# A change to a kernel

A Trainium2 kernel in Tile for eight cores. Each change is traced through the code before it is run; then its result is given, and at the end why.

## The reference

~~~python
import math
import jax, jax.numpy as jnp
from jax import lax
import numpy as np
D_MODEL = 1024
BATCH = 1
SEQ = 2048
DEPTH = 1
MIX_WIDTH = D_MODEL
ATT_WIDTH = MIX_WIDTH // 2
CONV_WIDTH = MIX_WIDTH - ATT_WIDTH
ATT_HEADS = 4
ATT_DH = ATT_WIDTH // (2 * ATT_HEADS)
ATT_VH = 2 * ATT_DH
CONV_GROUPS = 8
CONV_K = 3
D_FF = ((8 * D_MODEL // 3 + 255) // 256) * 256
N_BUCKETS = 32
MAX_DISTANCE = 128
Q_BLOCK = 128
EPS = 1e-6
IN_WIDTH = 3 * ATT_WIDTH + 3 * CONV_WIDTH
kernel_name = 'hybrid_diffattn_shortconv_encoder'
def rms_norm(x, g):
    xf = x.astype(jnp.float32)
    y = xf * lax.rsqrt(jnp.mean(xf * xf, axis=-1, keepdims=True) + EPS)
    return (y * g.astype(jnp.float32)).astype(x.dtype)
def t5_bucket(rel):
    n_half = N_BUCKETS // 2
    max_exact = n_half // 2
    ret = jnp.where(rel > 0, n_half, 0).astype(jnp.int32)
    n = jnp.abs(rel).astype(jnp.int32)
    nf = jnp.maximum(n, 1).astype(jnp.float32)
    large = max_exact + (jnp.log(nf / max_exact) / math.log(MAX_DISTANCE / max_exact)
                         * (n_half - max_exact)).astype(jnp.int32)
    large = jnp.minimum(large, n_half - 1)
    return ret + jnp.where(n < max_exact, n, large)
def lambda_init_fn(layer_idx):
    return 0.8 - 0.6 * math.exp(-0.3 * layer_idx)
def diff_attention(q, k, v, lam, rel_bias):
    B, S, _ = q.shape
    q = q.reshape(B, S, ATT_HEADS, 2, ATT_DH) * (ATT_DH ** -0.5)
    k = k.reshape(B, S, ATT_HEADS, 2, ATT_DH)
    v = v.reshape(B, S, ATT_HEADS, ATT_VH)
    n_blk = S // Q_BLOCK
    q_blocks = q.reshape(B, n_blk, Q_BLOCK, ATT_HEADS, 2, ATT_DH).transpose(1, 0, 2, 3, 4, 5)
    starts = jnp.arange(n_blk, dtype=jnp.int32) * Q_BLOCK
    k_pos = jnp.arange(S, dtype=jnp.int32)
    def block(args):
        q_blk, start = args
        q_pos = start + jnp.arange(Q_BLOCK, dtype=jnp.int32)
        bucket = t5_bucket(k_pos[None, :] - q_pos[:, None])
        bias = jnp.transpose(rel_bias[bucket], (2, 0, 1)).astype(jnp.float32)
        s = jnp.einsum('bqhcd,bkhcd->bhcqk', q_blk, k,
                       preferred_element_type=jnp.float32) + bias[None, :, None]
        p = jax.nn.softmax(s, axis=-1)
        a = p[:, :, 0] - lam * p[:, :, 1]
        return jnp.einsum('bhqk,bkhe->bqhe', a.astype(v.dtype), v)
    o = lax.map(block, (q_blocks, starts))
    return o.transpose(1, 0, 2, 3, 4).reshape(B, S, ATT_HEADS, ATT_VH)
def short_conv(u, w):
    up = jnp.pad(u, ((0, 0), (1, 1), (0, 0)))
    return up[:, :-2] * w[0] + up[:, 1:-1] * w[1] + up[:, 2:] * w[2]
def setup_float32(seed: int = 0) -> dict:
    key = jax.random.key(0)
    ks = jax.random.split(key, 20)
    f32 = jnp.float32
    nrm = lambda k, shape, scale: jax.random.normal(k, shape, f32) * scale
    return {
        'x': jax.random.normal(ks[0], (BATCH, SEQ, D_MODEL), f32),
        'norm_mix_g': 1.0 + nrm(ks[1], (DEPTH, D_MODEL), 0.02),
        'w_in': nrm(ks[2], (DEPTH, D_MODEL, IN_WIDTH), D_MODEL ** -0.5),
        'lambda_q1': nrm(ks[3], (DEPTH, ATT_DH), 0.1),
        'lambda_k1': nrm(ks[4], (DEPTH, ATT_DH), 0.1),
        'lambda_q2': nrm(ks[5], (DEPTH, ATT_DH), 0.1),
        'lambda_k2': nrm(ks[6], (DEPTH, ATT_DH), 0.1),
        'subln_g': 1.0 + nrm(ks[7], (DEPTH, ATT_VH), 0.02),
        'rel_bias': nrm(ks[8], (N_BUCKETS, ATT_HEADS), 0.5),
        'conv_w': nrm(ks[9], (DEPTH, CONV_K, CONV_WIDTH), CONV_K ** -0.5),
        'w_out': nrm(ks[10], (DEPTH, MIX_WIDTH, D_MODEL), MIX_WIDTH ** -0.5),
        'norm_ffn_g': 1.0 + nrm(ks[11], (DEPTH, D_MODEL), 0.02),
        'w_gate': nrm(ks[12], (DEPTH, D_MODEL, D_FF), D_MODEL ** -0.5),
        'w_up': nrm(ks[13], (DEPTH, D_MODEL, D_FF), D_MODEL ** -0.5),
        'w_down': nrm(ks[14], (DEPTH, D_FF, D_MODEL), D_FF ** -0.5),
        'final_g': 1.0 + nrm(ks[15], (D_MODEL,), 0.02),
    }
def reference_float32(x, norm_mix_g, w_in, lambda_q1, lambda_k1, lambda_q2, lambda_k2, subln_g,
              rel_bias, conv_w, w_out, norm_ffn_g, w_gate, w_up, w_down, final_g):
    B, S, _ = x.shape
    for l in range(DEPTH):
        u = rms_norm(x, norm_mix_g[l])
        proj = jnp.einsum('bsd,de->bse', u, w_in[l])
        q, k, v, bg, cg, hv = jnp.split(
            proj, np.cumsum([ATT_WIDTH, ATT_WIDTH, ATT_WIDTH, CONV_WIDTH, CONV_WIDTH]).tolist(), axis=-1)
        lam_init = lambda_init_fn(l)
        lam = (jnp.exp(jnp.sum(lambda_q1[l].astype(jnp.float32) * lambda_k1[l].astype(jnp.float32)))
               - jnp.exp(jnp.sum(lambda_q2[l].astype(jnp.float32) * lambda_k2[l].astype(jnp.float32)))
               + lam_init)
        att = diff_attention(q, k, v, lam, rel_bias)
        att = rms_norm(att, subln_g[l]) * (1.0 - lam_init)
        att = att.reshape(B, S, ATT_WIDTH)
        conv = bg * short_conv(cg * hv, conv_w[l])
        mixed = jnp.concatenate([att, conv.astype(att.dtype)], axis=-1)
        x = x + jnp.einsum('bse,ed->bsd', mixed, w_out[l])
        z = rms_norm(x, norm_ffn_g[l])
        hid = jax.nn.silu(jnp.einsum('bsd,df->bsf', z, w_gate[l])) * jnp.einsum('bsd,df->bsf', z, w_up[l])
        x = x + jnp.einsum('bsf,fd->bsd', hid, w_down[l])
    return rms_norm(x, final_g)
_drawn_inputs = setup_float32
def setup_float32(seed=0):
    import zlib
    import numpy as np
    out = dict(_drawn_inputs(seed))
    spreads = {}
    factors = {'lambda_q1': 4.691,
     'lambda_k1': 3.414,
     'lambda_q2': 8.0,
     'subln_g': 5.848,
     'norm_ffn_g': 4.87,
     'final_g': 2.859}
    for name, (base, spread) in spreads.items():
        noise = np.random.default_rng([zlib.crc32(name.encode()), seed]).standard_normal(out[name].shape)
        drawn = base * np.exp(spread * noise) if base else spread * noise
        out[name] = __import__('jax').numpy.asarray(drawn.astype(out[name].dtype))
    for name, factor in factors.items():
        out[name] = (out[name] * factor).astype(out[name].dtype)
    return out
def setup_inputs():
    return {k: jnp.asarray(v).astype(jnp.bfloat16) for k, v in setup_float32(0).items()}
def reference(**inputs):
    out = reference_float32(**{k: v.astype(jnp.float32) for k, v in inputs.items()})
    return jax.tree.map(lambda v: v.astype(jnp.bfloat16), out)
~~~

## The kernel

This version passes the check below. Lines that stand in the diff are not repeated here, as marked.

~~~python
# ... lines 1 to 4 stand in the diff
import concourse.tile as tile
from concourse import mybir
F32 = mybir.dt.float32
BF = mybir.dt.bfloat16
# ... lines 9 to 19 stand in the diff
    n_half, max_exact = 16, 8
    ret = np.where(rel > 0, n_half, 0).astype(np.int32)
    n = np.abs(rel).astype(np.int32)
    nf = np.maximum(n, 1).astype(np.float32)
    large = max_exact + (
        np.log(nf / np.float32(max_exact)) / np.float32(math.log(128 / max_exact)) * np.float32(n_half - max_exact)
    ).astype(np.int32)
    large = np.minimum(large, n_half - 1)
    return ret + np.where(n < max_exact, n, large)
def _tables():
# ... lines 30 to 42 stand in the diff
    out = outs[0][:]
    ins = {k: v[:] for k, v in ins.items()}
    onehot_np, per_core_np = _tables()
# ... lines 46 to 57 stand in the diff
        ps = st.enter_context(tc.psum_pool(name="ps", bufs=3))
# ... lines 59 to 78 stand in the diff
        nc.gpsimd.dma_start(out=vec[8:16, :], in_=ins["norm_ffn_g"][0].rearrange("(t p) -> t p", p=128))
        nc.gpsimd.dma_start(out=vec[16:28, :], in_=ins["conv_w"][0].rearrange("k (t p) -> (k t) p", p=128))
# ... lines 81 to 88 stand in the diff
            return t
        wi = w_in.rearrange("(t p) n -> p t n", p=128)
        w_k = load_w(wi[:, :, 512:1024])
# ... lines 92 to 98 stand in the diff
        nc.vector.memset(warm[:], 0.0)
# ... lines 100 to 121 stand in the diff
        msum = cp.tile([128, 2], F32, name="msum")
        def rstd_of(dst, a, b, p=128):
            m = wk.tile([128, 1], F32, name="m", tag="m", bufs=4)
            nc.vector.scalar_tensor_tensor(out=m[:p, :], in0=a, scalar=EPS, in1=b, op0=OP.add, op1=OP.add)
            nc.gpsimd.tensor_tensor(out=dst, in0=m[:p, :], in1=mhalf[:p, 0:1], op=OP.pow)
        def sq_act(src, acc_out, n=D):
            s_ = wk.tile([128, 512], BF, name="sqa", tag="sqa")
            nc.scalar.activation(s_[: src.shape[0], : src.shape[1]], src, ACT.Square, scale=n**-0.5, accum_out=acc_out)
        def sq_dve(src, acc_out, n=D):
            s_ = wk.tile([128, 512], BF, name="sqd", tag="sqd")
            nc.vector.scalar_tensor_tensor(
                out=s_[: src.shape[0], : src.shape[1]], in0=src, scalar=1.0 / n, in1=src, op0=OP.mult, op1=OP.mult,
                accum_out=acc_out,
            )
        ss = cp.tile([128, 3, 2], F32, name="ss")
        rstd = cp.tile([128, 4], F32, name="rstd")
        u = wk.tile([128, 2, D], BF, name="u", tag="P")
        uh = wk.tile([2, D], BF, name="uh", tag="oz")
        uT = ap.tile([128, 8, R + 2], BF, name="uT")
        gm = cp.tile([128, 32], F32, name="gm")
        def norm_sums(rt):
            sq_act(x_sb[:, rt, 0:512], ss[:, rt, 0:1])
            sq_dve(x_sb[:, rt, 512:1024], ss[:, rt, 1:2])
            rstd_of(rstd[:, rt : rt + 1], ss[:, rt, 0:1], ss[:, rt, 1:2])
        def norm_T(rt):
            nc.vector.tensor_scalar_mul(u[:, rt, :], x_sb[:, rt, :], rstd[:, rt : rt + 1])
            tp = ps.tile([128, 8, 128], BF, name="tp", tag="s")
            for t in range(8):
                nc.tensor.transpose(tp[:, t, :], u[:, rt, t * 128 : (t + 1) * 128], ident[:])
            return tp
        def norm_g(rt, tp):
            for a in (0, 4):
                nc.vector.tensor_tensor(
                    out=uT[:, a : a + 4, 1 + rt * 128 : 1 + (rt + 1) * 128],
                    in0=tp[:, a : a + 4, :],
                    in1=gm[:, a : a + 4].unsqueeze(2).to_broadcast([128, 4, 128]),
                    op=OP.mult,
                )
        vps = ps.tile([128, 32], BF, name="vps", tag="s")
        norm_sums(0)
        norm_sums(1)
        nc.tensor.transpose(vps[:, 0:8], vec[0:8, :], ident[0:8, 0:8])
        nc.vector.tensor_copy(out=gm[:, 0:8], in_=vps[:, 0:8])
        tps = [norm_T(0), norm_T(1)]
        norm_g(0, tps[0])
        norm_g(1, tps[1])
# ... lines 168 to 180 stand in the diff
                for t in range(8):
                    nc.tensor.matmul(
# ... lines 183 to 206 stand in the diff
                dma.ins, trigger.name,
                mybir.DependencyInfo(mybir.DependencyClass.Sync, mybir.DependencyReason.DATA), reason="behind the gather",
            )
        w_bg = wp.tile([128, 8, 512], BF, name="w", tag="w")
        gate(nc.sync.dma_start(out=w_bg[:], in_=wi[:, :, 1536:2048]))
        wo = w_out.rearrange("(t p) n -> p t n", p=128)
        w_o = [load_w(wo[:, :, i * 512 : (i + 1) * 512]) for i in range(2)]
        wgr = w_gate.rearrange("(t p) n -> p t n", p=128)
        wur = w_up.rearrange("(t p) n -> p t n", p=128)
        w_g, w_u = [], []
        for i in range(6):
            sl = slice(i * 512, min(DFF, (i + 1) * 512))
            w_g.append(load_w(wgr[:, :, sl]))
            w_u.append(load_w(wur[:, :, sl]))
        wdr = w_down.rearrange("(t p) n -> p t n", p=128)
        w_d = []
        for i in range(6):
            t = wp.tile([128, 4, D], BF, name="w", tag="w")
            n = min(4, NF - 4 * i)
            nc.sync.dma_start(out=t[:, :n, :], in_=wdr[:, 4 * i : 4 * i + n, :])
            w_d.append(t)
        tph = ps.tile([128, 8, 2], BF, name="tph", tag="s")
        for t in range(8):
            nc.tensor.transpose(tph[:, t, :], uh[:, t * 128 : (t + 1) * 128], ident[0:2, 0:2])
        for i, col in ((0, 0), (1, R + 1)):
            nc.vector.tensor_tensor(
                out=uT[:, :, col : col + 1], in0=tph[:, :, i : i + 1], in1=gm[:, 0:8].unsqueeze(2), op=OP.mult
            )
# ... lines 235 to 252 stand in the diff
        for ct in range(4):
            p_ = big()
            for half, w_ in ((0, w_cg), (1, w_hv)):
                for t in range(8):
                    nc.tensor.matmul(
                        p_[:, half, 0 : R + 2], w_[:, t, ct * 128 : (ct + 1) * 128], uT[:, t, :], start=t == 0, stop=t == 7
                    )
            cg = wk.tile([128, R + 2], F32, name="cg", tag="cg")
            g_ = wk.tile([128, R + 2], F32, name="g_", tag="g_")
            nc.scalar.copy(out=cg[:], in_=p_[:, 0, 0 : R + 2])
            nc.vector.tensor_mul(g_[:], cg[:], p_[:, 1, 0 : R + 2])
            nc.vector.tensor_scalar_mul(c4[:, ct, :], g_[:, 0:R], gm[:, 16 + ct : 17 + ct])
            for k in (1, 2):
                nc.vector.scalar_tensor_tensor(
# ... lines 267 to 294 stand in the diff
        nc.vector.tensor_mul(lp[:, 0, :], lam_v[:, 0, :], lam_v[:, 1, :])
        nc.vector.tensor_mul(lp[:, 1, :], lam_v[:, 2, :], lam_v[:, 3, :])
        nc.vector.tensor_reduce(out=ls[:], in_=lp[:], axis=AX.X, op=OP.add)
# ... lines 298 to 387 stand in the diff
                        )
                else:
# ... lines 390 to 453 stand in the diff
                    in0=tp[:, a : a + 4, :],
# ... lines 455 to 489 stand in the diff
            x2 = wk.tile([128, D], F32, name="x2", tag="x2")
            y = wk.tile([128, D], BF, name="y", tag="y")
            for n in range(2):
                sl = slice(n * 512, (n + 1) * 512)
                for f in range(NF):
                    nc.tensor.matmul(
                        p_[:, n, :], hid[:, f, rt * 128 : (rt + 1) * 128],
                        w_d[f // 4][:, f % 4, sl], start=f == 0, stop=f == NF - 1,
                    )
                nc.vector.tensor_tensor(out=x2[:, sl], in0=p_[:, n, :], in1=x1[:, rt, sl], op=OP.add)
                sq_act(x2[:, sl], ss[:, rt, n : n + 1])
                nc.vector.tensor_tensor(out=x2[:, sl], in0=x2[:, sl], in1=fg[:, sl], op=OP.mult)
            rstd_of(rstd[:, rt : rt + 1], ss[:, rt, 0:1], ss[:, rt, 1:2])
            nc.vector.tensor_scalar_mul(y[:, 0:512], x2[:, 0:512], rstd[:, rt : rt + 1])
            nc.scalar.mul(y[:, 512:1024], x2[:, 512:1024], rstd[:, rt : rt + 1])
            yall = wk.tile([128, 8, D], BF, name="yall", tag="yall")
            with tc.collective(replica_groups=[list(range(8))], shared_outs=[yall[:]], sems=1) as cc:
                inc = cc.remote_dma_broadcast_einops(yall[:], y[:], remote_sem=cc.sems[0], repeat="R p f -> S p R f")
                cc.wait_inc(cc.sems[0], inc, acquire=[yall[:]])
            nc.sync.dma_start(out=og[rt], in_=yall[:])
~~~

## The check

Each version is built for the chip and then run in the instruction-level simulator with its race detector on. The run must end, and the outputs must be finite and agree with the reference within bounds. A version can fail by a data race, a semaphore race, a deadlock, NaN or inf, wrong values, a read of memory that it has not written, or a refusal by the build. The simulator fills memory that was never written with NaN and refuses most reads of bytes that still belong to an earlier tile. Tile gives a tile its slot at its first write; tiles of one tag take their slots in the order in which the code first writes them, while other ready work may be reordered; a deadlock over slots is found when the kernel is built.

## Change 1, to the kernel above

~~~diff
--- before.py
+++ after.py
@@ -1,4 +1,5 @@
 import math
+from contextlib import ExitStack
 import numpy as np
 import ml_dtypes
 import concourse.bass as bass
@@ -9,11 +10,13 @@
 ACT = mybir.ActivationFunctionType
 OP = mybir.AluOpType
 AX = mybir.AxisListType
+ET = mybir.EngineType
 D, S, R = 1024, 2048, 256
 H, NF, DFF = 4, 22, 2816
 EPS = 1e-6
 VP = 130
-KVW = 1024 + 2 * H * VP
+VO, QO, CW = R, R + 2 * VP, 2 * R + 2 * VP
+EVERY = [list(range(8))]
 def input_shard_spec():
     return {}
 def _bucket(rel):
@@ -30,13 +33,15 @@
     onehot = np.zeros((32, 512), np.float32)
     m = np.arange(511)
     onehot[_bucket(255 - m), m] = 1.0
-    per_core = np.zeros((8, 128, 16), np.float32)
+    per_core = np.zeros((8, 128, 32), np.float32)
     for p in range(8):
-        per_core[p, :, :8] = (np.arange(8) < p)[None, :]
-        per_core[p, :, 8] = p > 0
-        per_core[p, :, 9] = p < 7
-        per_core[p, 0, 10] = p > 0
-        per_core[p, 1, 10] = p < 7
+        for a in range(2):
+            first = p // 4 * 4 + 2 * a
+            per_core[p, :, a * 8 : a * 8 + 8] = (np.arange(8) < first)[None, :]
+            per_core[p, :, 16 + a] = first > 0
+            per_core[p, :, 18 + a] = first + 2 < 8
+        per_core[p, 0, 20] = p > 0
+        per_core[p, 1, 20] = p < 7
     return onehot, per_core
 def kernel(tc, ins, outs):
     nc = tc.nc
@@ -46,12 +51,13 @@
     onehot_d = nc.inline_tensor(onehot_np.astype(ml_dtypes.bfloat16), name="onehot")
     core_d = nc.inline_tensor(per_core_np, name="percore")
     ident_d = nc.inline_tensor(np.eye(128, dtype=np.float32).astype(ml_dtypes.bfloat16), name="ident")
-    scratch = nc.dram_tensor("bias_rows", [128, H, 512], BF)
+    scratch = nc.dram_tensor("bias_rows", [128, 512], BF)
     x = ins["x"][0]
     w_in, w_out = ins["w_in"][0], ins["w_out"][0]
     w_gate, w_up, w_down = ins["w_gate"][0], ins["w_up"][0], ins["w_down"][0]
     pid = nc.partition_id()
-    from contextlib import ExitStack
+    head = pid % 4
+    base = (pid // 4) * 4
     with ExitStack() as st:
         cp = st.enter_context(tc.sbuf_pool(name="const", bufs=1))
         wp = st.enter_context(tc.sbuf_pool(name="wts", bufs=10))
@@ -59,20 +65,20 @@
         sa = ExitStack()
         ap = sa.enter_context(tc.sbuf_pool(name="attn", bufs=1))
         wk = sa.enter_context(tc.sbuf_pool(name="work", bufs=2))
-        st.enter_context(tc.manual_schedule(engines={mybir.EngineType.PE, mybir.EngineType.Activation, mybir.EngineType.DVE}))
+        st.enter_context(tc.manual_schedule(engines={ET.PE, ET.Activation, ET.DVE}))
         x_sb = cp.tile([128, 2, D], BF, name="x_sb")
-        xh = ap.tile([2, D], BF, name="xh")
-        core = cp.tile([128, 16], F32, name="core")
+        xh = wk.tile([2, D], BF, name="xh", tag="oz")
+        core = cp.tile([128, 32], F32, name="core")
         ident = cp.tile([128, 128], BF, name="ident")
         vec = ap.tile([32, 128], BF, name="vec")
-        relb = cp.tile([32, H], BF, name="relb")
-        far = cp.tile([128, 2, H], BF, name="far")
+        relb = cp.tile([32, 1], BF, name="relb")
+        far = cp.tile([128, 2], BF, name="far")
         onehot = ap.tile([32, 512], BF, name="onehot")
         lam_v = ap.tile([128, 4, 64], BF, name="lam_v")
         fg = cp.tile([128, D], BF, name="fg")
         for rt in range(2):
             nc.sync.dma_start(out=x_sb[:, rt, :], in_=x[bass.ds(pid * R + rt * 128, 128), :])
-        nc.scalar.dma_start(out=relb[:], in_=ins["rel_bias"])
+        nc.scalar.dma_start(out=relb[:], in_=ins["rel_bias"][:, bass.ds(head, 1)])
         nc.scalar.dma_start(out=onehot[:], in_=onehot_d[:])
         nc.scalar.dma_start(out=ident[:], in_=ident_d[:])
         nc.scalar.dma_start(out=vec[0:8, :], in_=ins["norm_mix_g"][0].rearrange("(t p) -> t p", p=128))
@@ -81,8 +87,8 @@
         nc.gpsimd.dma_start(out=vec[28:29, :], in_=ins["subln_g"])
         for i, n in enumerate(("lambda_q1", "lambda_k1", "lambda_q2", "lambda_k2")):
             nc.gpsimd.dma_start(out=lam_v[:, i, :], in_=ins[n].to_broadcast([128, 64]))
-        nc.gpsimd.dma_start(out=far[:, 0, :], in_=ins["rel_bias"][15:16, :].to_broadcast([128, H]))
-        nc.gpsimd.dma_start(out=far[:, 1, :], in_=ins["rel_bias"][31:32, :].to_broadcast([128, H]))
+        nc.gpsimd.dma_start(out=far[:, 0 : 1], in_=ins["rel_bias"][15:16, bass.ds(head, 1)].to_broadcast([128, 1]))
+        nc.gpsimd.dma_start(out=far[:, 1 : 2], in_=ins["rel_bias"][31:32, bass.ds(head, 1)].to_broadcast([128, 1]))
         def load_w(src):
             t = wp.tile([128, 8, 512], BF, name="w", tag="w")
             nc.sync.dma_start(out=t[:, :, : src.shape[-1]], in_=src)
@@ -92,7 +98,7 @@
         nc.sync.dma_start(out=xh[0:1, :], in_=x[bass.ds((pid * R + (S - 1)) % S, 1), :])
         nc.sync.dma_start(out=xh[1:2, :], in_=x[bass.ds((pid * R + R) % S, 1), :])
         nc.sync.dma_start(out=core[:], in_=core_d[bass.ds(pid, 1), :, :].rearrange("o p f -> (o p) f"))
-        w_v = load_w(wi[:, :, 1024:1536])
+        w_q = load_w(wi[:, :, 0:512])
         def big():
             return ps.tile([128, 2, 512], F32, name="s", tag="s")
         warm = cp.tile([128, 128], BF, name="warm")
@@ -100,22 +106,16 @@
         wps = ps.tile([128, 128], F32, name="wps", tag="acc", bufs=1)
         for _ in range(28):
             nc.tensor.matmul(wps[:], warm[:], warm[:], start=True, stop=True)
-        rows = wk.tile([128, H, 512], BF, name="rows", tag="P")
-        for hp in range(2):
-            p_ = big()
-            for i in range(2):
-                h = hp * 2 + i
-                nc.tensor.matmul(
-                    p_[:, i, :], relb[:, h : h + 1].to_broadcast([32, 128]), onehot[:], start=True, stop=True
-                )
-            nc.vector.tensor_copy(out=rows[:, hp * 2 : hp * 2 + 2, 0:256], in_=p_[:, :, 0:256])
-            nc.scalar.copy(out=rows[:, hp * 2 : hp * 2 + 2, 256:512], in_=p_[:, :, 256:512])
-        W = ap.tile([128, H, 384], BF, name="W")
-        skew = bass.AP(scratch, 127, [[H * 512 - 1, 128], [512, H], [1, 384]])
+        rows = ap.tile([128, 512], BF, name="rows")
+        p_ = big()
+        nc.tensor.matmul(p_[:, 0, :], relb[:].to_broadcast([32, 128]), onehot[:], start=True, stop=True)
+        nc.vector.tensor_copy(out=rows[:, 0:256], in_=p_[:, 0, 0:256])
+        nc.scalar.copy(out=rows[:, 256:512], in_=p_[:, 0, 256:512])
+        W = ap.tile([128, 384], BF, name="W")
         nc.sync.dma_start(out=scratch[:], in_=rows[:])
-        w_q = load_w(wi[:, :, 0:512])
+        w_v = load_w(wi[:, :, 1024:1536])
         w_cg = load_w(wi[:, :, 2048:2560])
-        nc.sync.dma_start(out=W[:], in_=skew)
+        nc.sync.dma_start(out=W[:], in_=bass.AP(scratch, 127, [[511, 128], [1, 384]]))
         w_hv = load_w(wi[:, :, 2560:3072])
         mhalf = cp.tile([128, 2], F32, name="mhalf")
         nc.gpsimd.memset(mhalf[:], -0.5)
@@ -168,13 +168,13 @@
         sq_act(xh[:, 0:512], ss[0:2, 2, 0:1])
         sq_act(xh[:, 512:1024], ss[0:2, 2, 1:2])
         rstd_of(rstd[0:2, 2:3], ss[0:2, 2, 0:1], ss[0:2, 2, 1:2], p=2)
-        nc.vector.tensor_mul(rstd[0:2, 2:3], rstd[0:2, 2:3], core[0:2, 10:11])
+        nc.vector.tensor_mul(rstd[0:2, 2:3], rstd[0:2, 2:3], core[0:2, 20:21])
         nc.vector.tensor_scalar_mul(uh[:], xh[:], rstd[0:2, 2:3])
-        kv = ap.tile([128, KVW], BF, name="kv")
-        kva = ap.tile([128, 8, KVW], BF, name="kva")
-        qT = ap.tile([128, H, R], BF, name="qT")
-        vv = kv[:, 1024:].rearrange("p (k h e) -> p k h e", k=2, h=H)
-        nc.gpsimd.memset(vv[:, :, :, 128:130], 1.0)
+        kv = wk.tile([128, 8, CW], BF, name="kv", tag="P")
+        kva = ap.tile([128, 8, CW], BF, name="kva")
+        ks = kv[:].rearrange("p (d h) f -> p d h f", d=2)
+        for k in range(2):
+            nc.gpsimd.memset(kv[:, :, VO + k * VP + 128 : VO + (k + 1) * VP], 1.0)
         pk = [big(), ps.tile([128, 2, 512], F32, name="pk1", tag="acc", bufs=1)]
         for rt in range(2):
             for h in range(H):
@@ -183,24 +183,34 @@
                         pk[rt][:, 0, h * 128 : (h + 1) * 128], w_k[:, t, h * 128 : (h + 1) * 128],
                         uT[:, t, 1 + rt * 128 : 129 + rt * 128], start=t == 0, stop=t == 7,
                     )
-            eng = nc.scalar.copy if rt == 0 else nc.vector.tensor_copy
-            eng(
-                out=kv[:, 0:1024].rearrange("p (h k r) -> p k h r", h=H, k=2)[:, rt],
-                in_=pk[rt][:, 0, :].rearrange("p (h r) -> p h r", h=H),
-            )
+            for d, eng in ((0, nc.scalar.copy), (1, nc.vector.tensor_copy)):
+                eng(out=ks[:, d, :, rt * 128 : (rt + 1) * 128], in_=pk[rt][:, 0, :].rearrange("p (h r) -> p h r", h=H))
+        for hp in range(2):
+            p_ = big()
+            for i in range(2):
+                h = hp * 2 + i
+                for t in range(8):
+                    nc.tensor.matmul(
+                        p_[:, i, 0:R], w_q[:, t, h * 128 : (h + 1) * 128], uT[:, t, 1 : R + 1], start=t == 0, stop=t == 7
+                    )
+            for d, eng in ((0, nc.scalar.mul), (1, nc.vector.tensor_scalar_mul)):
+                eng(ks[:, d, hp * 2 : hp * 2 + 2, QO : QO + R], p_[:, :, 0:R], 0.125)
         for rt in range(2):
             p_ = big()
             for t in range(8):
                 nc.tensor.matmul(
                     p_[:, 0, :], uT[:, t, 1 + rt * 128 : 129 + rt * 128], w_v[:, t, :], start=t == 0, stop=t == 7
                 )
-            eng = nc.scalar.copy if rt == 0 else nc.vector.tensor_copy
-            eng(out=vv[:, rt, :, 0:128], in_=p_[:, 0, :].rearrange("p (h e) -> p h e", h=H))
-        cc_stack = ExitStack()
-        cc = cc_stack.enter_context(tc.collective(replica_groups=[list(range(8))], shared_outs=[kva[:]], sems=1))
-        inc = cc.remote_dma_broadcast_einops(kva[:], kv[:], remote_sem=cc.sems[0], repeat="R p f -> S p R f")
-        cc.wait_inc(cc.sems[0], inc, acquire=[kva[:]])
-        cc_stack.close()
+            for d, eng in ((0, nc.scalar.copy), (1, nc.vector.tensor_copy)):
+                eng(
+                    out=ks[:, d, :, VO + rt * VP : VO + rt * VP + 128],
+                    in_=p_[:, 0, :].rearrange("p (h e) -> p h e", h=H),
+                )
+        with tc.collective(replica_groups=EVERY, shared_outs=[kva[:]], sems=1) as cc:
+            inc = cc.remote_dma_broadcast_einops(
+                kva[:], kv[:], remote_sem=cc.sems[0], rearrange="R p S f -> S p R f"
+            )
+            cc.wait_inc(cc.sems[0], inc, acquire=[kva[:]])
         trigger = cc.last_trigger.ins
         def gate(dma):
             tc.add_manual_dep(
@@ -235,18 +245,6 @@
         vps = ps.tile([128, 32], BF, name="vps2", tag="s")
         nc.tensor.transpose(vps[:, 0:29], vec[0:29, :], ident[0:29, 0:29])
         nc.vector.tensor_copy(out=gm[:, 8:29], in_=vps[:, 8:29])
-        for hp in range(2):
-            p_ = big()
-            for i in range(2):
-                h = hp * 2 + i
-                for t in range(8):
-                    nc.tensor.matmul(
-                        p_[:, i, 0:R], w_q[:, t, h * 128 : (h + 1) * 128], uT[:, t, 1 : R + 1], start=t == 0, stop=t == 7
-                    )
-            if hp == 0:
-                nc.scalar.mul(qT[:, 0:2, :], p_[:, :, 0:R], 0.125)
-            else:
-                nc.vector.tensor_scalar_mul(qT[:, 2:4, :], p_[:, :, 0:R], 0.125)
         gate(nc.gpsimd.dma_start(out=fg[:], in_=ins["final_g"].unsqueeze(0).to_broadcast([128, D])))
         mixT = cp.tile([128, 8, R], BF, name="mixT")
         c4 = ap.tile([128, 4, R], F32, name="c4")
@@ -267,28 +265,42 @@
                     out=c4[:, ct, :], in0=g_[:, k : k + R], scalar=gm[:, 16 + 4 * k + ct : 17 + 4 * k + ct],
                     in1=c4[:, ct, :], op0=OP.mult, op1=OP.add,
                 )
-        dfar = cp.tile([128, H], F32, name="dfar")
-        fb = cp.tile([128, 2, H], F32, name="fb")
-        nb = cp.tile([128, 3, H], F32, name="nb")
-        farb = cp.tile([128, H, 8], F32, name="farb")
+        fb = cp.tile([128, 2], F32, name="fb")
+        dfar = cp.tile([128, 1], F32, name="dfar")
+        nb = cp.tile([128, 5], F32, name="nb")
+        farb = cp.tile([128, 16], F32, name="farb")
+        lc = cp.tile([128, 1], F32, name="lc")
         nc.vector.tensor_copy(out=fb[:], in_=far[:])
-        nc.vector.tensor_sub(dfar[:], fb[:, 0, :], fb[:, 1, :])
-        for h in range(H):
+        nc.vector.tensor_sub(dfar[:], fb[:, 0:1], fb[:, 1:2])
+        nc.vector.tensor_scalar(
+            out=farb[:], in0=core[:, 0:16], scalar1=dfar[:], scalar2=fb[:, 1:2], op0=OP.mult, op1=OP.add
+        )
+        nc.vector.tensor_scalar_mul(nb[:, 4:5], fb[:, 1:2], -1.0)
+        for i, col in ((0, 0), (2, 1)):
             nc.vector.tensor_scalar(
-                out=farb[:, h, :], in0=core[:, 0:8], scalar1=dfar[:, h : h + 1], scalar2=fb[:, 1, h : h + 1],
-                op0=OP.mult, op1=OP.add,
-            )
-        nc.vector.tensor_scalar_mul(nb[:, 0, :], fb[:, 1, :], -1.0)
-        nc.vector.tensor_scalar(out=nb[:, 1, :], in0=fb[:, 1, :], scalar1=core[:, 9:10], scalar2=-1.0, op0=OP.mult, op1=OP.mult)
-        nc.vector.tensor_scalar(out=nb[:, 2, :], in0=fb[:, 0, :], scalar1=core[:, 8:9], scalar2=-1.0, op0=OP.mult, op1=OP.mult)
-        E0 = ap.tile([128, H, 2, R], BF, name="E0")
-        E1 = ap.tile([128, H, 128], BF, name="E1")
-        E7 = ap.tile([128, H, 128], BF, name="E7")
-        for h in range(H):
-            nc.scalar.activation(E0[:, h, 0, :], W[:, h, 128:384], ACT.Exp, bias=nb[:, 0, h : h + 1])
-            nc.scalar.activation(E0[:, h, 1, :], W[:, h, 0:256], ACT.Exp, bias=nb[:, 0, h : h + 1])
-            nc.scalar.activation(E1[:, h, :], W[:, h, 0:128], ACT.Exp, bias=nb[:, 1, h : h + 1], scale=core[:, 9:10])
-            nc.scalar.activation(E7[:, h, :], W[:, h, 256:384], ACT.Exp, bias=nb[:, 2, h : h + 1], scale=core[:, 8:9])
+                out=nb[:, i : i + 2], in0=core[:, 16 + i : 18 + i], scalar1=fb[:, col : col + 1], scalar2=-1.0,
+                op0=OP.mult, op1=OP.mult,
+            )
+        expW = ap.tile([128, 384], BF, name="expW")
+        EP = ap.tile([128, 2, 128], BF, name="EP")
+        EN = ap.tile([128, 2, 128], BF, name="EN")
+        nc.scalar.activation(expW[:], W[:], ACT.Exp, bias=nb[:, 4:5])
+        nc.scalar.activation(lc[:], dfar[:], ACT.Exp)
+        for a in range(2):
+            nc.scalar.activation(EP[:, a, :], W[:, 256:384], ACT.Exp, bias=nb[:, a : a + 1], scale=core[:, 16 + a : 17 + a])
+            nc.scalar.activation(EN[:, a, :], W[:, 0:128], ACT.Exp, bias=nb[:, 2 + a : 3 + a], scale=core[:, 18 + a : 19 + a])
+        E = ap.tile([128, 2, 2, 2, 2, 128], BF, name="E")
+        nc.gpsimd.memset(E[:], 1.0)
+        for rt in range(2):
+            for sl in range(2):
+                for kt in range(2):
+                    for m in range(2):
+                        b = 2 * sl + kt - 2 * m - rt
+                        dst = E[:, rt, sl, kt, m, :]
+                        if abs(b) <= 1:
+                            nc.gpsimd.tensor_copy(out=dst, in_=expW[:, (1 - b) * 128 : (2 - b) * 128])
+                        elif b < 0:
+                            nc.gpsimd.tensor_copy(out=dst, in_=lc[:].to_broadcast([128, 128]))
         lp = cp.tile([128, 2, 64], F32, name="lp")
         ls = cp.tile([128, 2], F32, name="ls")
         nlam = cp.tile([128, 1], F32, name="nlam")
@@ -298,90 +310,106 @@
         nc.scalar.activation(ls[:], ls[:], ACT.Exp)
         nc.vector.tensor_sub(nlam[:], ls[:, 1:2], ls[:, 0:1])
         nc.vector.tensor_scalar_add(nlam[:], nlam[:], -(0.8 - 0.6))
+        qT = ap.tile([128, 2, 4, 128], BF, name="qT")
+        nc.vector.tensor_copy(
+            out=qT[:].rearrange("p t m r -> p m t r"),
+            in_=kva[:, bass.ds(base, 4), QO : QO + R].rearrange("p m (t r) -> p m t r", t=2),
+        )
+        ot = [ap.tile([128, 8, 128], BF, name=f"ot{rt}") for rt in range(2)]
+        oa = [ap.tile([128, 8, 128], BF, name=f"oa{rt}") for rt in range(2)]
+        for rt in range(2):
+            nc.gpsimd.memset(ot[rt][:], 0.0)
         def new_acc():
             return ps.tile([128, 2, 512], F32, name="acc", tag="acc", bufs=1)
-        def scores(h, r, P):
+        def acc_view(acc):
+            return acc[:, :, 0:258].rearrange("p q (c e) -> p q c e", c=2)
+        def scores(rt, a, r, P):
             s_ = big()
             for kt in range(2):
                 for c in range(2):
                     nc.tensor.matmul(
                         s_[:, c, kt * R : (kt + 1) * R],
-                        kva[c * 64 : (c + 1) * 64, r, h * R + kt * 128 : h * R + (kt + 1) * 128],
-                        qT[c * 64 : (c + 1) * 64, h, :],
+                        kva[c * 64 : (c + 1) * 64, r, kt * 128 : (kt + 1) * 128],
+                        qT[c * 64 : (c + 1) * 64, rt, 2 * a : 2 * a + 2, :].rearrange("p m r -> p (m r)"),
                         start=True,
                         stop=True,
                     )
-            nc.scalar.activation(P[:, r, :, :], s_[:], ACT.Exp, bias=farb[:, h, r : r + 1])
-        def near(h, P):
-            own = P[:, bass.ds(pid, 1), :, :].rearrange("p o c (k q) -> p (o c) k q", k=2)
+            nc.scalar.activation(P[:, r, :, :], s_[:], ACT.Exp, bias=farb[:, a * 8 + r : a * 8 + r + 1])
+        def near(rt, a, P):
+            own = P[:, bass.ds(base + 2 * a, 2), :, :]
+            e = E[:, rt].rearrange("p s k m r -> p s (k m r)").unsqueeze(2).to_broadcast([128, 2, 2, 512])
+            nc.vector.tensor_tensor(out=own, in0=own, in1=e, op=OP.mult)
+            if rt == 0:
+                edge, tab = P[:, bass.ds((base + 2 * a + 7) % 8, 1), :, 256:384], EP
+            else:
+                edge, tab = P[:, bass.ds((base + 2 * a + 2) % 8, 1), :, 128:256], EN
+            edge = edge.rearrange("p o c q -> p (o c) q")
             nc.vector.tensor_tensor(
-                out=own, in0=own, in1=E0[:, h, :, :].unsqueeze(1).to_broadcast([128, 2, 2, R]), op=OP.mult
-            )
-            nxt = P[:, bass.ds((pid + 1) % 8, 1), :, 128:256].rearrange("p o c q -> p (o c) q")
-            nc.vector.tensor_tensor(
-                out=nxt, in0=nxt, in1=E1[:, h, :].unsqueeze(1).to_broadcast([128, 2, 128]), op=OP.mult
-            )
-            prv = P[:, bass.ds((pid + 7) % 8, 1), :, 256:384].rearrange("p o c q -> p (o c) q")
-            nc.vector.tensor_tensor(
-                out=prv, in0=prv, in1=E7[:, h, :].unsqueeze(1).to_broadcast([128, 2, 128]), op=OP.mult
-            )
-        def values(h, r, qt, P, acc):
+                out=edge, in0=edge, in1=tab[:, a, :].unsqueeze(1).to_broadcast([128, 2, 128]), op=OP.mult
+            )
+        def values(r, m, P, acc):
             for kt in range(2):
                 first, last = r == 0 and kt == 0, r == 7 and kt == 1
                 for c in range(2):
                     nc.tensor.matmul(
-                        acc[:, qt, c * 129 : (c + 1) * 129],
-                        P[:, r, c, kt * R + qt * 128 : kt * R + (qt + 1) * 128],
-                        kva[:, r, 1024 + (kt * H + h) * VP : 1024 + (kt * H + h) * VP + 129],
+                        acc[:, m, c * 129 : (c + 1) * 129],
+                        P[:, r, c, kt * R + m * 128 : kt * R + (m + 1) * 128],
+                        kva[:, r, VO + kt * VP : VO + kt * VP + 129],
                         start=first and c == 0,
                         stop=last,
                         skip_group_check=True,
                     )
         def evac(acc):
             oz = wk.tile([128, 2, 2, 129], F32, name="oz", tag="oz")
-            nc.vector.tensor_copy(out=oz[:], in_=acc[:, :, 0:258].rearrange("p q (c e) -> p q c e", c=2))
+            nc.vector.tensor_copy(out=oz[:], in_=acc_view(acc))
             return oz
-        def combine(oz, qts):
+        def combine(oz, ms):
             z = wk.tile([128, 2, 2], F32, name="z", tag="z")
             o = wk.tile([128, 2, 128], F32, name="o", tag="o")
             an = wk.tile([128, 2, 128], BF, name="an", tag="an")
             so = wk.tile([128, 2], F32, name="so", tag="so")
-            a, b = qts[0], qts[-1] + 1
-            nc.vector.reciprocal(z[:, a:b, :], oz[:, a:b, :, 128])
-            nc.vector.tensor_scalar_mul(z[:, a:b, 1], z[:, a:b, 1], nlam[:, 0:1])
-            for qt in qts:
-                nc.vector.tensor_scalar_mul(o[:, qt, :], oz[:, qt, 0, 0:128], z[:, qt, 0:1])
+            so2 = wk.tile([128, 2], F32, name="so2", tag="so2")
+            lo, hi = ms[0], ms[-1] + 1
+            nc.vector.reciprocal(z[:, lo:hi, :], oz[:, lo:hi, :, 128])
+            nc.vector.tensor_scalar_mul(z[:, lo:hi, 1], z[:, lo:hi, 1], nlam[:, 0:1])
+            for m in ms:
+                nc.vector.tensor_scalar_mul(o[:, m, :], oz[:, m, 0, 0:128], z[:, m, 0:1])
                 nc.vector.scalar_tensor_tensor(
-                    out=o[:, qt, :], in0=oz[:, qt, 1, 0:128], scalar=z[:, qt, 1:2], in1=o[:, qt, :],
+                    out=o[:, m, :], in0=oz[:, m, 1, 0:128], scalar=z[:, m, 1:2], in1=o[:, m, :],
                     op0=OP.mult, op1=OP.add,
                 )
-                sq_dve(o[:, qt, :], so[:, qt : qt + 1], n=128)
-            so2 = wk.tile([128, 2], F32, name="so2", tag="so2")
-            nc.vector.tensor_scalar_add(so2[:, a:b], so[:, a:b], EPS)
-            nc.gpsimd.tensor_tensor(out=so2[:, a:b], in0=so2[:, a:b], in1=mhalf[:, a:b], op=OP.pow)
+                sq_dve(o[:, m, :], so[:, m : m + 1], n=128)
+            nc.vector.tensor_scalar_add(so2[:, lo:hi], so[:, lo:hi], EPS)
+            nc.gpsimd.tensor_tensor(out=so2[:, lo:hi], in0=so2[:, lo:hi], in1=mhalf[:, lo:hi], op=OP.pow)
             return o, so2, an
-        def to_mix(h, res, qts):
-            o, so2, an = res
+        def to_out(rt, a, res):
             tp = ps.tile([128, 2, 128], BF, name="tpa", tag="s")
-            a, b = qts[0], qts[-1] + 1
-            for qt in qts:
-                nc.vector.tensor_scalar_mul(an[:, qt, :], o[:, qt, :], so2[:, qt : qt + 1])
-            for qt in qts:
-                nc.tensor.transpose(tp[:, qt, :], an[:, qt, :], ident[:])
+            for m, (o, so2, an) in enumerate(res if len(res) == 2 else (res, res)):
+                nc.vector.tensor_scalar_mul(an[:, m, :], o[:, m, :], so2[:, m : m + 1])
+                nc.tensor.transpose(tp[:, m, :], an[:, m, :], ident[:])
             nc.vector.tensor_scalar(
-                out=mixT[:, h, a * 128 : b * 128].rearrange("p (q r) -> p q r", r=128), in0=tp[:, a:b, :],
-                scalar1=gm[:, 28:29], scalar2=0.8, op0=OP.mult, op1=OP.mult,
-            )
+                out=ot[rt][:, bass.ds(base + 2 * a, 2), :], in0=tp[:], scalar1=gm[:, 28:29], scalar2=0.8,
+                op0=OP.mult, op1=OP.mult,
+            )
+        def exchange(rt):
+            with tc.collective(replica_groups=EVERY, shared_outs=[oa[rt][:]], sems=1) as cc:
+                inc = cc.remote_dma_broadcast_einops(
+                    oa[rt][:], ot[rt][:], remote_sem=cc.sems[0], rearrange="R p S f -> S p R f"
+                )
+                cc.wait_inc(cc.sems[0], inc, acquire=[oa[rt][:]])
+        def receive(rt):
+            nc.vector.tensor_copy(out=mixT[:, 0:4, rt * 128 : (rt + 1) * 128], in_=oa[rt][:, bass.ds(base, 4), :])
+        passes = [(0, 0), (0, 1), (1, 0), (1, 1)]
         plan = [(), (0, 1, 2), (3, 4, 5), (6, 7)]
-        Pp = accp = resp = None
+        Pp = resp = None
         bgp = ps.tile([128, 4, R], F32, name="bgp", tag="acc", bufs=1)
-        for h in range(H):
+        for n, (rt, a) in enumerate(passes):
             P = wk.tile([128, 8, 2, 512], BF, name="P", tag="P")
             acc = None
             for g in range(4):
                 for r in (2 * g, 2 * g + 1):
-                    scores(h, r, P)
-                if h == 0:
+                    scores(rt, a, r, P)
+                if n == 0:
                     for t in range(8):
                         nc.tensor.matmul(
                             bgp[:, g, :], w_bg[:, t, g * 128 : (g + 1) * 128], uT[:, t, 1 : R + 1], start=t == 0, stop=t == 7
@@ -390,64 +418,47 @@
                     if g == 1:
                         acc = new_acc()
                     for r in plan[g]:
-                        for qt in range(2):
-                            values(h - 1, r, qt, Pp, acc)
+                        for m in range(2):
+                            values(r, m, Pp, acc)
                     if g == 2 and resp is not None:
-                        to_mix(h - 2, resp, (0, 1))
-            if h == 0:
+                        to_out(*passes[n - 2], resp)
+                        if n == 3:
+                            exchange(0)
+            if n == 0:
                 nc.vector.tensor_mul(mixT[:, 4:8, :], c4[:], bgp[:])
             else:
                 oz = evac(acc)
-            near(h, P)
-            if h > 0:
+            near(rt, a, P)
+            if n > 0:
                 resp = combine(oz, (0, 1))
             Pp = P
-        def proj(p_, rt, es, first, last):
+        x1 = cp.tile([128, 2, D], F32, name="x1")
+        zT = cp.tile([128, 8, R], BF, name="zT")
+        hid = cp.tile([128, NF, R], BF, name="hid")
+        po = [None, None]
+        nc.scalar.activation(nlam[:], nlam[:], ACT.Silu)
+        def proj(rt, es, first, last):
+            if first:
+                po[rt] = big()
             for n in range(2):
                 for i, e in enumerate(es):
                     nc.tensor.matmul(
-                        p_[:, n, :], mixT[:, e, rt * 128 : (rt + 1) * 128], w_o[n][:, e, :],
+                        po[rt][:, n, :], mixT[:, e, rt * 128 : (rt + 1) * 128], w_o[n][:, e, :],
                         start=first and i == 0, stop=last and i == len(es) - 1,
                     )
-        po = [big(), None]
-        x1 = cp.tile([128, 2, D], F32, name="x1")
         def residual(rt):
             for n in range(2):
                 sl = slice(n * 512, (n + 1) * 512)
                 nc.vector.tensor_tensor(out=x1[:, rt, sl], in0=po[rt][:, n, :], in1=x_sb[:, rt, sl], op=OP.add)
                 sq_act(x1[:, rt, sl], ss[:, rt, n : n + 1])
             rstd_of(rstd[:, rt : rt + 1], ss[:, rt, 0:1], ss[:, rt, 1:2])
-        proj(po[0], 0, (4, 5, 6, 7, 0, 1), True, False)
-        to_mix(2, resp, (0, 1))
-        acc = new_acc()
-        accv = acc[:, :, 0:258].rearrange("p q (c e) -> p q c e", c=2)
-        for r in range(8):
-            values(3, r, 0, Pp, acc)
-        r0 = combine(accv, (0,))
-        proj(po[0], 0, (2,), False, False)
-        for r in range(8):
-            values(3, r, 1, Pp, acc)
-        po[1] = big()
-        proj(po[1], 1, (4, 5, 6, 7), True, False)
-        to_mix(3, r0, (0,))
-        r1 = combine(accv, (1,))
-        proj(po[0], 0, (3,), False, True)
-        residual(0)
-        proj(po[1], 1, (0, 1, 2), False, False)
-        to_mix(3, r1, (1,))
-        proj(po[1], 1, (3,), False, True)
-        sa.close()
-        bp = st.enter_context(tc.sbuf_pool(name="ffn", bufs=1, reuse_waits="tile"))
-        wk = st.enter_context(tc.sbuf_pool(name="work2", bufs=2, reuse_waits="tile"))
-        u2 = bp.tile([128, 2, D], BF, name="u2")
-        zT = bp.tile([128, 8, R], BF, name="zT")
-        hid = bp.tile([128, NF, R], BF, name="hid")
         def scale_T(rt):
-            nc.vector.tensor_scalar_mul(u2[:, rt, 0:512], x1[:, rt, 0:512], rstd[:, rt : rt + 1])
-            nc.scalar.mul(u2[:, rt, 512:1024], x1[:, rt, 512:1024], rstd[:, rt : rt + 1])
+            u2 = wk.tile([128, D], BF, name="u2", tag="P")
+            nc.vector.tensor_scalar_mul(u2[:, 0:512], x1[:, rt, 0:512], rstd[:, rt : rt + 1])
+            nc.scalar.mul(u2[:, 512:1024], x1[:, rt, 512:1024], rstd[:, rt : rt + 1])
             tp = ps.tile([128, 8, 128], BF, name="tp2", tag="s")
             for t in range(8):
-                nc.tensor.transpose(tp[:, t, :], u2[:, rt, t * 128 : (t + 1) * 128], ident[:])
+                nc.tensor.transpose(tp[:, t, :], u2[:, t * 128 : (t + 1) * 128], ident[:])
             for a in (0, 4):
                 nc.vector.tensor_tensor(
                     out=zT[:, a : a + 4, rt * 128 : (rt + 1) * 128],
@@ -455,35 +466,55 @@
                     in1=gm[:, 8 + a : 12 + a].unsqueeze(2).to_broadcast([128, 4, 128]),
                     op=OP.mult,
                 )
-        def gate_up(p_, fp, c0, c1):
+        def ffn_in(fs, c0, c1):
+            n, w = len(fs), c1 - c0
+            p_ = big()
             for half, wl in ((0, w_g), (1, w_u)):
-                for i in range(2):
-                    f = fp * 2 + i
+                for i, f in enumerate(fs):
                     w_, o_ = wl[f // 4], (f % 4) * 128
                     for t in range(8):
                         nc.tensor.matmul(
-                            p_[:, half, i * R + c0 : i * R + c1], w_[:, t, o_ : o_ + 128], zT[:, t, c0:c1],
+                            p_[:, half, i * w : (i + 1) * w], w_[:, t, o_ : o_ + 128], zT[:, t, c0:c1],
                             start=t == 0, stop=t == 7,
                         )
-        def glu(p_, fp):
             sg = wk.tile([128, 512], BF, name="sg", tag="sg")
-            nc.scalar.activation(sg[:], p_[:, 0, :], ACT.Silu)
+            nc.scalar.activation(sg[:, 0 : n * w], p_[:, 0, 0 : n * w], ACT.Silu)
             nc.vector.tensor_tensor(
-                out=hid[:, fp * 2 : fp * 2 + 2, :].rearrange("p a b -> p (a b)"), in0=sg[:], in1=p_[:, 1, :], op=OP.mult
-            )
+                out=hid[:, fs[0] : fs[0] + n, c0:c1], in0=sg[:, 0 : n * w].rearrange("p (a b) -> p a b", a=n),
+                in1=p_[:, 1, 0 : n * w].rearrange("p (a b) -> p a b", a=n), op=OP.mult,
+            )
+        proj(0, (4, 5, 6, 7), True, False)
+        receive(0)
+        proj(0, (0, 1, 2, 3), False, True)
+        residual(0)
+        acc = new_acc()
+        av = acc_view(acc)
+        for r in range(8):
+            values(r, 0, Pp, acc)
+        to_out(1, 0, resp)
+        resp = combine(av, (0,))
+        for r in range(8):
+            values(r, 1, Pp, acc)
         scale_T(0)
+        proj(1, (4, 5, 6, 7), True, False)
+        res1 = combine(av, (1,))
+        ffn_in((0, 1), 0, 128)
+        to_out(1, 1, (resp, res1))
+        exchange(1)
+        ffn_in((2, 3), 0, 128)
+        ffn_in((4, 5), 0, 128)
+        receive(1)
+        proj(1, (0, 1, 2, 3), False, True)
         residual(1)
-        early = [big(), new_acc()]
-        for i in range(2):
-            gate_up(early[i], i, 0, 128)
+        for f in (6, 8, 10):
+            ffn_in((f, f + 1), 0, 128)
         scale_T(1)
-        for i in range(2):
-            gate_up(early[i], i, 128, 256)
-            glu(early[i], i)
-        for fp in range(2, NF // 2):
-            p_ = big()
-            gate_up(p_, fp, 0, R)
-            glu(p_, fp)
+        for f in (0, 4, 8):
+            ffn_in((f, f + 1, f + 2, f + 3), 128, 256)
+        sa.close()
+        wk = st.enter_context(tc.sbuf_pool(name="work2", bufs=2, reuse_waits="tile"))
+        for f in range(12, NF, 2):
+            ffn_in((f, f + 1), 0, R)
         og = out[0].rearrange("(r t p) d -> t p r d", r=8, t=2)
         for rt in range(2):
             p_ = big()
~~~

### Trace

1. Hunks in order.
   - Imports and constants: `VO`=256, `QO`=516, `CW`=772. Per-core masks become 32 columns wide.
   - Loads: `relb`, `far`, `rows` and `W` shrink to one head, `head = pid % 4`, `base = (pid // 4) * 4`. `xh` joins tag "oz".
   - `kv` moves to tag "P" as [128,8,772], carries K, V and Q, and is scattered with "R p S f -> S p R f".
   - Bias tables `expW`, `EP`, `EN`, `E`, `lc` are new. `qT` is read out of `kva`.
   - `ot`/`oa` carry a second exchange for each `rt`. The passes become (rt, a).
   - `nlam` gets a Silu activation after the pass loop. `zT`, `hid` move to `cp`. The FFN is split into column halves.

2. First exchange. Core R writes `ks[:, d, h]`, so destination S = 4d+h gets head S % 4. K fills 0:256, V 256:516 including the ones from `memset(... VO + k * VP + 128 : VO + (k + 1) * VP`, and Q fills 516:772. Every column of all 8 blocks has a writer: K by `rt` and `d`, Q by `hp` and `d`, V by `rt` and `d`. Nothing unwritten is sent.

3. Does the skewed window stay in bounds and give the right offset? `bass.AP(scratch, 127, [[511, 128], [1, 384]])` reads row p, column 127 - p + j. For p=0 that is 127..510; for p=127, 0..383. Column m holds rel 255 - m, so W[p,j] has rel 128 + p - j. `expW[:, (1 - b) * 128 ...]` then gives rel 128b + p - q, which is right for b = -1, 0, 1.

4. Near corrections. Query block is 2(base+2a+m)+rt and key block 2(base+2a+sl)+kt, so b = `2 * sl + kt - 2 * m - rt`. Own slots start from `fb[:, 1:2]` because the mask is `arange(8) < first`; b < -1 is repaired by `lc` = exp(dfar), b > 1 by the memset 1.0. Edge with rt=0: core first-1, kt=1, m=0 is columns 256:384, which matches. Edge with rt=1: core first+2, kt=0, m=1 is 128:256, which matches. At first=0 the wrapped slot 7 has mask 0, scale 0 and bias 0, so the factor is 1.

5. Output exchange. `ot[rt]` is zeroed, then passes (rt,0) and (rt,1) fill slots base..base+3. Core S receives block R from R in base..base+3 carrying head R % 4, and `receive` puts `oa[rt][:, bass.ds(base, 4), :]` in `mixT[:, 0:4, ...]`. Head order is right. `exchange(0)` sits at n=3, g=2, after `to_out(*passes[1], resp)`: both `rt`=0 passes are in.

6. Slots of tag "P" (2): u, kv, P0..P3, u2, u2. P0 needs u gone and P1 needs kv gone; both readers stand earlier in the code. The first `u2` comes after the last `values(r, 1, Pp, acc)`, with P2 already consumed in pass n=3. Tag "oz": xh, uh, then the `oz` tiles, whose predecessors are read by the halo transposes earlier. The local send of `kv` is a reader whose tracking lies inside the collective helper; the lines do not show it unordered.

7. PSUM. Tag "s" has 3 slots of 2 banks and "acc" one slot of 2, 8 banks in all. While `po[1]` stays open, `ffn_in`, "tpa" and `ffn_in` rotate through the two other slots. The earlier code held `po[0]` across three later "s" tiles, so slots come from a free pool, and no cycle forms. Weights: at `ffn_in((10, 11), 0, 128)` the live tiles are at most w_o (2) plus three gate/up pairs (6), under 10. The 14th tile needs four releases, and w_k, w_q, w_v, w_cg supply them early.

8. SBUF bytes for each partition.
   - `cp`: 35,246 (x1 8192, zT 4096, hid 11264, mixT 4096, x_sb 4096, fg 2048, the rest 1454).
   - `ap`: 40,288 (kva 12352, uT 4128, c4 4096, E 4096, ot and oa 8192, qT 2048, the rest 5376).
   - `wk`: 50,320 (P 32768, oz 4128, cg and g_ 4128, sqa and sqd 4096, o, an, sg 5120, small 80).
   - `wts`: 81,920.
   - The sum is 207,774 against about 212,992 usable by the Trainium skill's SBUF page. Some 5 KB remains for rounding of small tiles, so it fits.

9. Result tuples. `to_out` takes `(res, res)` for a 3-tuple and the pair `(resp, res1)` at the end; `so2[:, m]` and `o[:, m]` are written by the matching single-m combine. Indices agree. The tag "o" has 2 slots, and the pass-2 result is used by `to_out(1, 0, resp)` before the second single combine.

10. The new line `nc.scalar.activation(nlam[:], nlam[:], ACT.Silu)` writes `nlam` in place. What does it overwrite, and who reads it afterwards? `nlam` is -lam, set once by `nc.vector.tensor_scalar_add(nlam[:], nlam[:], -(0.8 - 0.6))`. Loop trips n=1, 2, 3 call `combine(oz, (0, 1))` for passes 0, 1, 2 and read the true value: they stand before the activation.

11. Pass 3, (rt, a) = (1, 1), is combined after the loop: `resp = combine(av, (0,))` and `res1 = combine(av, (1,))`. Each runs `z[:, lo:hi, 1] * nlam[:, 0:1]`. No line between recomputes `nlam`. Tile orders the read behind the Activation write, since that is the traced dependency, so there is no race: both combines surely see silu(-lam).

12. Size of the error. The Trainium skill's ScalarE page gives out = func(scale * in + bias), so the new value is nlam·sigmoid(nlam). With lam = 0.2 that is -0.09 in place of -0.2; with lam = 1, -0.27 in place of -1. Only lam at 0 would leave it unchanged. The sub-norm that follows does not restore the mix of the two softmaxes, because it rescales a different direction.

13. Reach. Pass (1,1) makes the rt=1 rows of cores base+2 and base+3 for every head: 4 × 128 = 512 of 2048 rows. The attention branch is strong (`subln_g` × 5.848, then × 0.8), about 3 times the residual after `w_out`, so the final norm cannot hide it. All values stay finite.

14. Remaining places. `gate_up`'s replacement writes `hid` for f 0..11 in both halves and for f 12..21 over 0:R, all before `w_d` reads them. `sa.close()` follows the last use of the old `wk`, and the following `ffn_in` calls take the new `wk`.

15. Weighing: layout, tables, slots and space hold on the printed lines. The overwritten `nlam` is certain on every schedule and no earlier stop was found. The forecast is finite outputs with a quarter of the rows wrong; the small doubt left is a lam near zero or a loose bound.

Verdict before the run: it gives wrong values (chance of passing: 6 in 100).

### Result

The version gave wrong values.

~~~text
AssertionError: relative error 9.867499e-02 > 2e-2
assert 0.09867499464688907 < 0.02
~~~

## Trying a fix

Step 11 of the trace holds the fault: both single-m combines of pass 3 read silu(-lam), which fits the reported relative error 0.09867 against 2e-2. The repair must keep `nlam` intact; sending the Silu result to a tile of its own retains the activation.

~~~diff
--- before.py
+++ after.py
@@ -437,5 +437,6 @@
         hid = cp.tile([128, NF, R], BF, name="hid")
         po = [None, None]
-        nc.scalar.activation(nlam[:], nlam[:], ACT.Silu)
+        silu_warm = cp.tile([128, 1], F32, name="silu_warm")
+        nc.scalar.activation(silu_warm[:], nlam[:], ACT.Silu)
         def proj(rt, es, first, last):
             if first:
~~~

Every combine now multiplies by the same -lam, so the rows of pass (1, 1) should agree like the others. The new tile holds 4 bytes per partition, or at most one small padded slot, against about 5 KB free; nothing reads it, as with the scratch of `sq_act`. Only a second value error hidden under the first remains, and the traced layouts and bias tables speak against it. Chance of passing: 93 in 100.

The patched version passed the check.

The run confirms that the private output tile removes the value error on this check; the patched version was not run on a chip. The patch cures the fault: `nlam` keeps its value for both late combines. The Silu activation stays at its place in the code, and only a [128, 1] tile is added, so no part of the change is given up. The printed lines show no other place to mend.

## Why change 1 failed

The deciding rule comes from the code: an in-place write changes every later read of the tile. Tile orders those reads behind the write, so no race arises and only the values can show the slip. Before the change, no printed line wrote `nlam` after its last `tensor_scalar_add`, so every combine read the finished value. A chip would be harmed too, since an ACTIVATE computes func(scale * in + bias) there as well (not run).

The trace in hindsight. The forecast was right. Step 10 decided it by asking who reads `nlam` after the in-place write, and step 11 found the two late combines.

The -0.09 and -0.27 of step 12 recount correctly, as do the 512 rows of step 13. Step 6 is loose on one reader: the halo transposes read `uh`, while `xh` is last read by `nc.vector.tensor_scalar_mul(uh[:], xh[:], rstd[0:2, 2:3])`, which also comes earlier.

The patched version keeps every other line and adds one small tile. Its pass settles, for this check, the space margin of step 8, the slot rotation of step 7, and the helper's local send left open in step 6. The failing message settles the doubt in step 15 about lam or a loose bound.

To carry over. When a change adds an instruction that writes its own input, such as this activation, list every later read of that tile, including those in helpers called after the loop, and check that none needs the old value.
